# Two-stage transformer stack with differential attention, gated linear attention and Fourier mixing

A Trainium2 kernel in Tile, and a series of changes to it. Each change is traced through the code, then its result is given.

The kernel keeps the residual stream as eight [128, 512] tiles in SBUF and runs `block1` and then `block2`, the latter over a 512-column stream and a 256-column context stream. Projection weights arrive by DMA into the "raw" pool and are split into high and low parts, and each projection runs three matmuls per 128-row chunk, accumulated in a PSUM bank. In `mixer2`, `diff` computes differential attention per head into `don` and `dss`, `gla` runs a gated linear attention with a loop of seven levels, and `fourier` adds a third mixer; the results are joined and projected. TensorE does matmuls and transposes, ScalarE the activations, VectorE most elementwise work. Tracked dependencies on tiles order the engines, and each pool tag has a fixed number of slots that are taken at first write and given back after the last reader.

## The inputs

The reference program's inputs, by name, type and shape:

~~~text
x: float32 [1, 512, 1024]
norm1: float32 [2, 1024]
w_in: float32 [2, 1024, 5120]
b_gate: float32 [2, 2048]
w_br: float32 [2, 512, 1024]
w_o: float32 [2, 1024, 1024]
norm2: float32 [2, 1024]
w_up: float32 [2, 1024, 5632]
conv_w: float32 [2, 3, 2816]
conv_b: float32 [2, 2816]
w_down: float32 [2, 2816, 1024]
norm_f: float32 [1024]
c_2: float32 [1, 1024]
ctx_2: float32 [1, 256, 1024]
c_ctx_2: float32 [1024]
w_mod_2: float32 [2, 1024, 6144]
b_mod_2: float32 [2, 6144]
norm_g_2: float32 [2, 4, 1024]
w_in_2: float32 [2, 1024, 3584]
w_out_2: float32 [2, 1024, 1024]
hg_lb_logits_2: float32 [2, 2, 512]
hg_onorm_2: float32 [2, 128]
da_lambda_2: float32 [2, 4, 32]
da_subln_2: float32 [2, 64]
w_ffn_in_2: float32 [2, 1024, 5632]
w_ffn_out_2: float32 [2, 2816, 1024]
~~~

## The kernel

This version passes the check below. Parts that the changes do not touch are left out, as marked.

~~~python
import math
from contextlib import ExitStack
import numpy as np
import concourse.bacc as bacc
import concourse.bass as bass
import concourse.tile as tile
from concourse import mybir
F32 = mybir.dt.float32
F32R = mybir.dt.float32r
U8 = mybir.dt.uint8
AF = mybir.ActivationFunctionType
ALU = mybir.AluOpType
AX = mybir.AxisListType
PSUM = bass.MemoryType.PSUM
P = 128
D = 1024
T = 512
TC = 256
DEPTH = 2
KT = D // P
NEG = -1.0e30
EPS = 1e-6
FF = 2816
FGROUPS = ((0, 8), (8, 8), (16, 6))
class Split:
    def __init__(self, hi, lo):
        self.hi, self.lo = hi, lo
    def f32(self):
        return self.hi.bitcast(F32)
class Stream:
    def __init__(self, name, n, v, x):
        self.name, self.n, self.v, self.x, self.acc = name, n, v, x, None
class Net:
    def __init__(self, ctx, tc, io):
        self.tc, self.nc, self.io = tc, tc.nc, io
        pool = lambda name, bufs, **kw: ctx.enter_context(tc.tile_pool(name=name, bufs=bufs, **kw))
        self.pc = pool("const", 1)
        self.px = pool("resid", 1)
        self.praw = pool("raw", 3)
        self.pw = pool("wsplit", 2)
        self.ps = pool("tmp", 5)
        self.psm = pool("small", 4)
        self.n = 0
        self.consts()
    def nm(self, s):
        self.n += 1
        return f"{s}_{self.n}"
    def atile(self, name, shape=(P, 1024), dt=F32):
        return self.pa.tile(list(shape), dt, tag="A", name=self.nm(name))
    def gtile(self, name, shape=(P, 1024), dt=F32):
        return self.pg.tile(list(shape), dt, tag="G", name=self.nm(name))
    def pair(self, name, n=T, g=False):
        t = (self.gtile if g else self.atile)(name, (P, 2, n), F32R)
        return Split(t[:, 0, :], t[:, 1, :])
    def work(self, name, n=1024):
        return self.pk.tile([P, n], F32, tag="w", name=self.nm(name))
    def tmp(self, name, n=T, dt=F32):
        if n <= TC:
            return self.ps.tile([P, n], dt, tag="th", name=self.nm(name), bufs=4)
        return self.ps.tile([P, n], dt, tag="t", name=self.nm(name))
    def small(self, name, n=1):
        return self.psm.tile([P, n], F32, tag=f"s{n}", name=self.nm(name))
    def bank(self, tag="mm", n=512):
        pool = self.pp[tag] if tag in self.pp else self.pp["at"]
        return pool.tile([P, n], F32, tag="bank", name=self.nm(tag))
    def consts(self):
        nc, pc, io = self.nc, self.pc, self.io
        c = pc.tile([P, 3, P], F32, tag="cmat", name="cmat")
        nc.sync.dma_start(c, io["cmat"])
        self.ident, self.ones, self.smask = (c[:, i, :] for i in range(3))
        self.eps = pc.tile([P, 1], F32, tag="eps", name="eps")
        nc.vector.memset(self.eps, EPS)
        self.vec1 = pc.tile([P, io["vec1"].shape[1]], F32, tag="vec1", name="vec1")
        nc.sync.dma_start(self.vec1, io["vec1"])
    def weights(self, src, kt, cols):
        nc = self.nc
        step = max(1, 1024 // cols)
        out = []
        for k0 in range(0, kt, step):
            kn = min(step, kt - k0)
            hi = self.pw.tile([P, kn, cols], F32R, tag="whi", name=self.nm("whi"))
            lo = self.pw.tile([P, kn, cols], F32R, tag="wlo", name=self.nm("wlo"))
            raw = self.praw.tile([P, kn, cols], F32, tag="raw", name=self.nm("raw"))
            nc.sync.dma_start(raw, src[:, k0:k0 + kn, :])
            nc.scalar.copy(hi, raw)
            nc.vector.tensor_tensor(lo, raw, hi.bitcast(F32), ALU.subtract)
            out += [(hi[:, j, :], lo[:, j, :]) for j in range(kn)]
        return out
    def mm3(self, out, lh, ll, rh, rl, start, stop):
        mm = self.nc.tensor.matmul
        mm(out, lh, rh, start=start, stop=False)
        mm(out, lh, rl, start=False, stop=False)
        mm(out, ll, rh, start=False, stop=stop)
    def proj_t(self, out, w, c0, xs, start=True, stop=True):
        for k, x in enumerate(xs):
            hi, lo = w[k]
            self.mm3(out, hi[:, c0:c0 + P], lo[:, c0:c0 + P], x.hi, x.lo,
                     start and k == 0, stop and k == len(xs) - 1)
    def proj_n(self, out, w, c0, n, xs, t0):
        mm = self.nc.tensor.matmul
        last = len(xs) - 1
        for k, x in enumerate(xs):
            hi, lo = w[k]
            xh, xl = x.hi[:, t0:t0 + P], x.lo[:, t0:t0 + P]
            mm(out, xh, hi[:, c0:c0 + n], start=k == 0, stop=False)
            mm(out, xh, lo[:, c0:c0 + n], start=False, stop=False)
            mm(out, xl, hi[:, c0:c0 + n], start=False, stop=k == last)
    def split(self, dst, src, lo_src=None):
        nc = self.nc
        nc.scalar.copy(dst.hi, src)
        nc.vector.tensor_tensor(dst.lo, src, dst.f32(), ALU.subtract)
    def sumsq(self, acc, src, first, n=T):
        nc = self.nc
        if first:
            nc.scalar.square(acc, src)
        else:
            sq = self.tmp("sq", n)
            nc.scalar.square(sq, src)
            nc.vector.tensor_tensor(acc, acc, sq, ALU.add)
    def rstd_cols(self, acc, nb, dim):
        nc = self.nc
        ps = self.bank("ss")
        for b in range(nb):
            nc.tensor.matmul(ps[:, b:b + 1], acc[:, b * P:(b + 1) * P], self.ones[:, 0:1], start=True, stop=True)
        sd = self.small("sd", 4)
        nc.scalar.activation(sd[:, :nb], ps[:, :nb], AF.Sqrt, bias=self.eps, scale=1.0 / dim)
        r = self.small("r", 4)
        nc.vector.reciprocal(r[:, :nb], sd[:, :nb])
        return r
    def rstd_bcast(self, acc, nb, dim):
        nc = self.nc
        r = self.rstd_cols(acc, nb, dim)
        bc = self.bank("bc")
        for b in range(nb):
            dg = self.psm.tile([P, P], F32, tag="diag", name=self.nm("diag"), bufs=2)
            nc.vector.tensor_scalar(dg, self.ident, r[:, b:b + 1], None, ALU.mult)
            nc.tensor.matmul(bc[:, b * P:(b + 1) * P], self.ones, dg, start=True, stop=True)
        return bc, r
    def v1(self, l, name, i):
        off = VEC1[name] + l * VEC1_LAYER
        return self.vec1[:, off + i:off + i + 1]
    def gained(self, l, name, k):
        nc = self.nc
        h = self.pair("h")
        g = self.v1(l, name, k)
        nc.scalar.mul(h.hi, self.x[k], g)
        nc.vector.scalar_tensor_tensor(h.lo, self.x[k], g, h.f32(), ALU.mult, ALU.subtract)
        return h
    def token_factor(self, acc):
        bc, r = self.rstd_bcast(acc, 4, D)
        out = self.pv1.tile([P, T], F32, tag="fac", name=self.nm("fac"), bufs=1)
        self.nc.scalar.copy(out, bc)
        return out, r
    def scope(self, banks=None, **pools):
        st = ExitStack()
        for attr, (name, bufs) in pools.items():
            setattr(self, attr, st.enter_context(self.tc.tile_pool(name=self.nm(name), bufs=bufs)))
        if banks:
            self.pp = {t: st.enter_context(self.tc.tile_pool(name=self.nm(t), bufs=n, space=PSUM))
                       for t, n in banks.items()}
        return st
    def load_x(self):
        self.x = []
        for k in range(KT):
            x = self.px.tile([P, T], F32, tag=f"x{k}", name=f"x{k}")
            self.nc.sync.dma_start(x, self.io["xT"][k])
            self.x.append(x)
    def block1(self, layers):
        self.load_x()
        with self.scope(pa=("act", 16), pg=("gate", 8), pv1=("conv", 2)):
            for l in range(layers):
                with self.scope(pk=("work", 3), pv=("vals", 1), banks={"mm": 2, "sc": 3, "at": 2, "po": 1}):
                    acc = self.mixer1(l, None if l else "load")
                with self.scope(pmod=("mod", 2), banks={"mm": 6, "at": 2}):
                    self.ffn1(l, acc)
        return self.acc1
    def mixer1(self, l, first):
        nc, io = self.nc, self.io
        if first:
            self.acc1 = self.px.tile([P, T], F32, tag="acc", name=self.nm("acc"))
# ... lines 181 to 187 left out
        def proj_qk(c, n, scale):
            tiles = []
            for i in range(n):
                if i % 2 == 0:
                    t = self.atile("qk", (P, 2, T))
                w = self.weights(io["w_in_t"][l, c + i], KT, P)
                ps = self.bank()
                self.proj_t(ps, w, 0, hs)
                dst = t[:, i % 2, :]
                nc.vector.scalar_tensor_tensor(dst, ps, scale, fac, ALU.mult, ALU.mult)
                tiles.append(dst)
            return tiles
        vb = self.pv.tile([P, 4, 256], F32, tag="vb", name=self.nm("vb"))
# ... lines 201 to 211 left out
        va = [self.pv.tile([P, 12, 65], F32, tag=f"va{b}", name=self.nm("va")) for b in range(4)]
# ... lines 213 to 221 left out
        on = [[self.pv.tile([P, 256], F32, tag=f"o{m}{b}", name=self.nm("onat")) for b in range(4)] for m in range(2)]
# ... lines 223 to 253 left out
        acc = self.px.tile([P, T], F32, tag="acc", name=self.nm("acc"))
# ... lines 255 to 263 left out
    def after(self, ins, before):
        unwrap = lambda i: getattr(i, "ins", i)
        self.tc.add_manual_dep(unwrap(ins), unwrap(before).name,
                               mybir.DependencyInfo(mybir.DependencyClass.NoSync, mybir.DependencyReason.DATA),
                               reason="activation table")
    def ffn1(self, l, acc):
# ... lines 270 to 274 left out
        for gi, (f0, fn) in enumerate(FGROUPS):
            hid = []
            for f in range(f0, f0 + fn):
# ... lines 278 to 283 left out
                a = self.pv1.tile([P, T + 2], F32, tag="conv", name=self.nm("conv"))
# ... lines 285 to 298 left out
            if gi == len(FGROUPS) - 1:
                self.acc1 = self.px.tile([P, T], F32, tag="acc", name=self.nm("acc"))
# ... lines 301 to 324 left out
    def dsw(self, s, qa, ka, va, on):
        nc = self.nc
        bias0 = self.pv.tile([P, 256], F32, tag="bias0", name=self.nm("bias0"))
        nc.sync.dma_start(bias0, self.io["dswb"][s, :, 0:256])
        b12 = self.pk.tile([P, 1024], F32, tag="bias", name=self.nm("bias"), bufs=1)
        nc.sync.dma_start(b12, self.io["dswb"][s, :, 256:1280])
        for qi in range(4):
            kw = (qi + 1) * P
            s0 = self.tmp("s0")
            s12 = self.pk.tile([P, 1024], F32, tag="s12", name=self.nm("s12"), bufs=2)
# ... lines 335 to 368 left out
    def stick(self, h, qb, kb, vb, on):
        nc = self.nc
        j, r = h // 2, 64 * (h % 2)
        for qi in range(4):
# ... lines 373 to 379 left out
            g = self.pk.tile([P, T + 2], F32, tag="stay", name=self.nm("stay"), bufs=1)
# ... lines 381 to 389 left out
    def heads_t(self, on, name):
        out = []
        for j in range(2):
            pt = self.bank("at")
            for b in range(4):
                self.nc.tensor.transpose(pt[:, b * P:(b + 1) * P], on[b][:, j * P:(j + 1) * P], self.ident)
            o = self.pair(name)
            self.split(o, pt)
            out.append(o)
        return out
    def v2(self, name, i=0, n=1):
        return self.vec2[:, VEC2[name] + i:VEC2[name] + i + n]
    def setup2(self):
        nc, io = self.nc, self.io
        pc = self.pc
        self.vec2 = pc.tile([P, io["vec2"].shape[1]], F32, tag="vec2", name="vec2")
        nc.sync.dma_start(self.vec2, io["vec2"])
        self.mods = [[pc.tile([P, 48], F32, tag=f"mod{l}{v}", name=f"mod{l}{v}") for v in range(2)] for l in range(DEPTH)]
    def consts2(self):
        nc, io = self.nc, self.io
        pc = self.pcx
        self.masks = pc.tile([P, 7, P], U8, tag="masks", name="masks")
        with self.scope(pt=("masktmp", 1)):
            mf = self.pt.tile([P, 7, P], F32, tag="mf", name="mf")
            nc.sync.dma_start(mf, io["masks"])
            nc.gpsimd.tensor_copy(self.masks, mf)
        cm = pc.tile([P, 3, P], F32, tag="cmat2", name="cmat2")
# ... lines 417 to 422 left out
        rows = pc.tile([P, io["rows2"].shape[0]], F32, tag="rows", name="rows")
        nc.sync.dma_start(rows, io["rows2"].partition_broadcast(P))
        for l in range(DEPTH):
# ... lines 426 to 431 left out
            e = pc.tile([P, 2], F32, tag=f"lam{l}", name=f"lam{l}")
# ... lines 433 to 437 left out
            d = pc.tile([P, 1], F32, tag=f"lamd{l}", name=f"lamd{l}")
            nc.vector.tensor_scalar(d, e[:, 1:2], e[:, 0:1], init, ALU.subtract, ALU.subtract)
            self.neglam.append(d)
        lb = pc.tile([P, DEPTH, 8], F32, tag="lb", name="lb")
        self.half = pc.tile([P, DEPTH, 8], F32, tag="half", name="half")
        self.nhalf = pc.tile([P, DEPTH, 8], F32, tag="nhalf", name="nhalf")
        self.mid = pc.tile([P, DEPTH, 8], F32, tag="mid", name="mid")
        x0, x1 = self.v2("lb", 0, 8), self.v2("lb", 8, 8)
        m = self.small("lbm", 8)
        e = self.psm.tile([P, 2, 8], F32, tag="lbe", name="lbe")
# ... lines 448 to 458 left out
    def cond(self):
        nc = self.nc
        cs = []
        for v in range(2):
            c = self.pmod.tile([P, D], F32, tag=f"c{v}", name=self.nm("c"), bufs=1)
            nc.sync.dma_start(c, self.io["cond"][v].partition_broadcast(P))
            s = self.pmod.tile([P, D], F32, tag="junk", name=self.nm("junk"), bufs=1)
            nc.scalar.activation(s, c, AF.Sigmoid)
            nc.vector.tensor_tensor(c, c, s, ALU.mult)
            cs.append(c)
        return cs
    def modulation(self, l):
        nc = self.nc
        cs = self.cond()
        for j in range(48):
            w = self.pmod.tile([P, D], F32, tag="w", name=self.nm("wmod"), bufs=2)
            nc.sync.dma_start(w, self.io["w_mod"][l, j])
            junk = self.pmod.tile([P, D], F32, tag="junk", name=self.nm("junk"), bufs=1)
# ... lines 477 to 485 left out
    def adaln(self, st, m, sc, sh, alloc):
# ... lines 487 to 489 left out
        for k in range(KT):
# ... lines 491 to 495 left out
            else:
                nc.scalar.activation(y, y, AF.Identity, bias=shift, scale=scale)
            h = alloc(k)
            self.split(h, y)
            hs.append(h)
        return hs
    def acc_tile(self, st):
        if st.name == "l":
            return self.px.tile([P, T], F32, tag="acc", name=self.nm("acc"))
        return self.pcx.tile([P, TC], F32, tag="accc", name=self.nm("acc"))
    def residual(self, st, acc, ys, m, gate):
        nc, n = self.nc, st.n
        bc, _ = self.rstd_bcast(acc, n // P, D)
        st.acc = self.acc_tile(st)
        for k in range(KT):
            t = self.tmp("r", n)
            nc.vector.tensor_tensor(t, ys[k], bc[:, :n], ALU.mult)
            nc.vector.scalar_tensor_tensor(st.x[k], t, m[:, 8 * gate + k:8 * gate + k + 1], st.x[k], ALU.mult, ALU.add)
            self.sumsq(st.acc, st.x[k], k == 0, n)
    def pairs(self, pool, tag, name, n, bufs=None):
        box = {}
        per = T // n
        def alloc(k):
            j = k % per
            if j == 0:
                box["t"] = pool.tile([P, per, 2, n], F32R, tag=tag, name=self.nm(name), **({"bufs": bufs} if bufs else {}))
            return Split(box["t"][:, j, 0, :], box["t"][:, j, 1, :])
        return alloc
    def etile(self, name, shape, dt=F32):
        return self.pe.tile(list(shape), dt, tag="E", name=self.nm(name))
    def evac(self, i, dst, src):
        if i % 2:
            self.nc.vector.tensor_copy(dst, src)
        else:
            self.nc.scalar.copy(dst, src)
    def proj2(self, l, i, hs, n, bank="mm"):
        w = self.weights(self.io["w_in2t"][l, i], KT, P)
        ps = self.bank(bank)
        self.proj_t(ps[:, :n], w, 0, hs)
        return ps[:, :n]
    def natural(self, l, st, hs, first, out, scale=1.0):
        nc = self.nc
        for i in range(out[0].shape[1] // 256):
            w = self.weights(self.io["w_in2n"][l, first + i], KT, 256)
            for b, o in enumerate(out):
                ps = self.bank()
                self.proj_n(ps[:, :256], w, 0, 256, hs, b * P)
                dst = o[:, 256 * i:256 * (i + 1)]
                if b % 2:
                    nc.vector.tensor_scalar(dst, ps[:, :256], scale, None, ALU.mult)
                else:
                    nc.scalar.mul(dst, ps[:, :256], scale)
    def mixers2(self, l, st, sc, hl, full):
        ml, mc = self.mods[l]
        lat = lambda: self.adaln(st, ml, 1, 0, self.pairs(self.ph, "H", "h", T))
        if full:
            hc = self.adaln(sc, mc, 1, 0, self.pairs(self.ph, "H", "hc", TC))
            self.diff_in(l, sc, hc, True)
            self.mixer2(l, sc, hc, sc, mc)
            hl = lat()
            self.diff_in(l, st, hl, True)
        else:
            self.diff_in(l, st, hl, True)
            hc = self.adaln(sc, mc, 1, 0, self.gpairs("hc"))
            self.diff_in(l, sc, hc, False)
            v = self.values(l, sc, hc)
            for h in range(4):
                self.states(l, sc, h, hc, v)
        nxt = (lambda: self.adaln(sc, mc, 4, 3, self.gpairs("hc"))) if full else None
        return self.mixer2(l, st, hl, sc, ml, nxt)
    def gpairs(self, name):
        box = {}
        def alloc(k):
            if k % 2 == 0:
                box["t"] = self.ttile(("FF", "KK", "QQ", "tree")[k // 2], (P, 2, 2, TC), F32R)
            return Split(box["t"][:, k % 2, 0, :], box["t"][:, k % 2, 1, :])
        return alloc
    def ttile(self, tag, shape, dt=F32):
        return self.pt.tile(list(shape), dt, tag=tag, name=self.nm(tag))
    def values(self, l, st, hs):
        nb = st.n // P
        t = self.pq.tile([P, nb, 512], F32, tag="v", name=self.nm("v"))
        v = [t[:, b, :] for b in range(nb)]
        self.natural(l, st, hs, 0, v, 0.5)
        return v
    def mixer2(self, l, st, hs, sc, m, nxt=None):
        nc, io, n = self.nc, self.io, st.n
        don = self.pq.tile([P, n // P, 256], F32, tag="don", name=self.nm("don"))
        dss = self.psm.tile([P, 4, 4], F32, tag="dss", name=self.nm("dss"))
        v = self.values(l, st, hs)
        og = []
        self.diff(l, st, sc, 0, don, dss)
        for h in range(4):
            if h < 3:
                self.diff(l, st, sc, h + 1, don, dss)
            og.append(self.gla(l, st, sc, h, hs, v))
        ut = self.fourier_in(l, st, hs)
        cat = self.pairs(self.ph, "H", "cat", n)
        da = self.diff_out(l, st, don, dss, cat)
        fo = self.fourier(l, st, ut, cat)
        hg = []
        for h in range(4):
            hg.append(cat(h))
            self.split(hg[h], og[h])
        cat = da + fo + hg
        out = nxt() if nxt else None
        per = 1024 // n
        acc = self.acc_tile(st)
        ys = []
        for i in range(KT):
# ... lines 606 to 608 left out
            if i % per == 0:
                t = self.etile("y", (P, per, n))
            ys.append(t[:, i % per, :])
            self.evac(i, ys[i], ps[:, :n])
            self.sumsq(acc, ys[i], i == 0, n)
        self.residual(st, acc, ys, m, 2)
        return out
    def view(self, a, off, *dims):
        return bass.AP(a.tensor, a.offset + off, [list(a.ap[0])] + [list(d) for d in dims])
    def gate_tanh(self, l, h, d, hs, n):
        t = self.pq.tile([P, n], F32, tag=f"th{d}", name=self.nm("th"))
        self.nc.scalar.activation(t, self.proj2(l, 4 + 4 * d + h, hs, n), AF.Tanh, scale=0.5)
        c = 4 * d + h
        return [t] + [x[:, l, c:c + 1] for x in (self.half, self.nhalf, self.mid)]
    def silu2(self, dst, ps, n):
        t = self.tmp("si", n)
        self.nc.scalar.activation(t, ps, AF.Tanh, scale=0.5)
        self.nc.vector.scalar_tensor_tensor(dst, t, 1.0, ps, ALU.add, ALU.mult)
    def state(self, st, h, kx, v):
        nc, mm = self.nc, self.nc.tensor.matmul
        if h == 0:
            st.states = self.pcx.tile([P, 4, 2, P], F32, tag="states", name=self.nm("states"))
        pt = self.bank("at")
        for i in range(4):
            nc.tensor.transpose(pt[:, i * P:(i + 1) * P], kx[:, i // 2, (i % 2) * P:(i % 2 + 1) * P], self.ident)
        kT = self.tmp("kT")
        nc.scalar.copy(kT, pt)
        ps = self.bank("at")
        for i in range(4):
            mm(ps[:, (i // 2) * P:(i // 2 + 1) * P], kT[:, i * P:(i + 1) * P], v[i % 2][:, h * P:(h + 1) * P],
               start=i % 2 == 0, stop=i % 2 == 1)
        nc.vector.tensor_copy(st.states[:, h, :, :], ps[:, 0:2 * P].rearrange("p (d v) -> p d v", d=2))
    def states(self, l, st, h, hs, v):
        nc, n = self.nc, st.n
        kx = self.pq.tile([P, 2, n], F32, tag="X2", name=self.nm("X2"))
        for d in range(2):
            t, half, nhalf, mid = self.gate_tanh(l, h, d, hs, n)
            g = self.tmp("g", n + 1)
            nc.gpsimd.memset(g[:, 0:1], 1.0)
            nc.vector.tensor_scalar(g[:, 1:n + 1] if d else g[:, n:0:-1], t, half, mid, ALU.mult, ALU.add)
            nc.vector.tensor_scalar(t, t, nhalf, half, ALU.mult, ALU.add)
            c = self.tmp("c", n)
            nc.vector.tensor_tensor_scan(c, g[:, 0:n], g[:, 0:n], 1.0, ALU.mult, ALU.bypass)
            nc.vector.tensor_tensor(kx[:, d, :], t, c if d else c[:, ::-1], ALU.mult)
        self.state(st, h, kx, v)
    def gla(self, l, st, sc, h, hs, v):
        nc, n = self.nc, st.n
        nb = n // P
        mm = nc.tensor.matmul
        ctx = st.name == "c"
        pq = self.pq
        F, K, Q = (self.ttile(t, (P, 2, n)) for t in ("FF", "KK", "QQ"))
        for d in range(2):
            t, half, nhalf, mid = self.gate_tanh(l, h, d, hs, n)
            nc.vector.tensor_scalar(F[:, 1 - d, :], t, half, mid, ALU.mult, ALU.add)
            nc.vector.tensor_scalar(K[:, d, :], t, nhalf, half, ALU.mult, ALU.add)
        q = pq.tile([P, n], F32, tag="q", name=self.nm("q"))
        self.silu2(q, self.proj2(l, h, hs, n), n)
        sg = pq.tile([P, n], F32, tag="sg", name=self.nm("sg"), bufs=2)
        self.silu2(sg, self.proj2(l, 18 + h, hs, n), n)
        nc.vector.tensor_tensor(Q, F, q.unsqueeze(1).broadcast_to([P, 2, n]), ALU.mult)
        A = pq.tile([P, n], F32, tag="As", name=self.nm("As"), bufs=2)
        nc.vector.tensor_tensor(A, K[:, 0, :], K[:, 1, :], ALU.add)
        S = pq.tile([P, n], F32, tag="S", name=self.nm("S"))
        ps = self.bank("lev")
        for c in range(nb):
            cs = slice(c * P, (c + 1) * P)
            mm(ps[:, cs], A[:, cs], q[:, cs], start=True, stop=True)
        nc.scalar.copy(S, ps[:, :n])
        tree = self.ttile("tree", (P, 2 * n))
        T_, to = F.rearrange("p d t -> p (d t)"), 0
        Kf, Qf = K[:, 0, :], Q[:, 0, :]
        def up(m, keys, queries, T_, to):
            nt, np_ = n // m, n // (2 * m)
            if queries:
                x = self.view(Qf, 0, [n + m, 2], [2 * m, np_], [1, m])
                nc.vector.tensor_tensor(x, x, self.view(T_, 1, [nt - 1, 2], [2, np_], [0, m]), ALU.mult)
            if keys:
                x = self.view(Kf, 0, [n + m, 2], [2 * m, np_], [1, m])
                nc.vector.tensor_tensor(x, x, self.view(T_, nt + 1, [-nt - 1, 2], [2, np_], [0, m]), ALU.mult)
            if np_ > 1:
                o = tree[:, to:to + nt].rearrange("p (d t) -> p d t", d=2)
                nc.vector.tensor_tensor(o, self.view(T_, 0, [nt, 2], [2, np_]), self.view(T_, 1, [nt, 2], [2, np_]), ALU.mult)
                return tree[:, to:to + nt], to + nt
            return None, to
        for i in range(7):
            m = 1 << i
            np_ = n // (2 * m)
            A = pq.tile([P, n], F32, tag="As", name=self.nm("As"), bufs=2)
            nc.scalar.copy(self.view(A, 0, [m, 2], [2 * m, np_], [1, m]), self.view(Kf, 0, [n + m, 2], [2 * m, np_], [1, m]))
            ps = self.bank("lev")
            for c in range(nb):
                mm(ps[:, c * P:(c + 1) * P], A[:, c * P:(c + 1) * P],
                   self.view(Qf, c * P, [2 * m, 64 // m], [n + m, 2], [1, m]), start=True, stop=True)
            c3 = lambda a: a.rearrange("p (c t) -> p c t", c=nb)
            nc.vector.copy_predicated(c3(S), self.masks[:, i, :].unsqueeze(1).broadcast_to([P, nb, P]), c3(ps[:, :n]))
            T_, to = up(m, True, True, T_, to)
        blk = lambda x, d, c: x[:, d, c * P:(c + 1) * P]
        ps = self.bank("lev")
        for i in range(nb):
            mm(ps[:, i * P:(i + 1) * P], blk(K, i % 2, i), blk(Q, 1 - i % 2, i ^ 1), start=True, stop=True)
        X1 = pq.tile([P, n], F32, tag="X1", name=self.nm("X1"))
        nc.scalar.copy(X1, ps[:, :n])
        T_, to = up(P, True, not ctx, T_, to)
        if ctx:
            self.state(st, h, K, v)
        else:
            X2 = pq.tile([P, 2, n], F32, tag="X2", name=self.nm("X2"))
            for j in range(2):
                ps = self.bank("lev")
                for i in range(2):
                    mm(ps[:, i * 256:(i + 1) * 256], blk(K, j, 2 * j + i), Q[:, 1 - j, 256 * (1 - j):256 * (2 - j)],
                       start=True, stop=True)
                nc.scalar.copy(X2[:, j, :], ps)
            up(2 * P, False, True, T_, to)
        po = self.bank("lev")
        ss = self.small("hss", 4)
        o = self.tmp("o", n)
        for j in range(nb):
            cs = slice(j * P, (j + 1) * P)
# ... lines 729 to 734 left out
            for i, (a, b) in enumerate(terms):
                mm(po[:, cs], a, b, start=i == 0, stop=i == len(terms) - 1)
            nc.scalar.activation(o[:, cs], po[:, cs], AF.Square, accum_out=ss[:, j:j + 1])
        r = self.small("hr", 4)
        nc.scalar.activation(r[:, :nb], ss[:, :nb], AF.Sqrt, bias=self.eps, scale=1.0 / P)
        nc.vector.reciprocal(r[:, :nb], r[:, :nb])
        pt = self.bank("at")
        for j in range(nb):
            cs = slice(j * P, (j + 1) * P)
            nc.vector.tensor_scalar(o[:, cs], po[:, cs], r[:, j:j + 1], None, ALU.mult)
            nc.tensor.transpose(pt[:, cs], o[:, cs], self.ident)
        if h % 2 == 0:
            self.og = self.etile("og", (P, 2, n))
        og = self.og[:, h % 2, :]
        nc.vector.scalar_tensor_tensor(og, pt[:, :n], self.onorm[l], sg, ALU.mult, ALU.mult)
        return og
    def diff_in(self, l, st, hs, queries):
        nc, n = self.nc, st.n
        nb = n // P
        lat = st.name == "l"
        pool = self.pq if lat else self.pcx
        nm = lambda s: f"{s}{st.name}"
        st.dk = pool.tile([P, 2, n], F32, tag=nm("dk"), name=self.nm("dk"))
        st.dv = pool.tile([P, nb, 256], F32, tag=nm("dv"), name=self.nm("dv"))
        if queries:
            st.dq = self.pq.tile([P, 2, n], F32, tag="dq", name=self.nm("dq"))
        if lat:
            cs = self.etile("rope", (P, 2, T))
            nc.sync.dma_start(cs, self.io["rope"])
        for first, dst, scale in [(14, st.dk, 1.0)] + ([(12, st.dq, 32.0 ** -0.5)] if queries else []):
            for i in range(2):
                ps = self.proj2(l, first + i, hs, n)
                if not lat:
                    nc.scalar.mul(dst[:, i, :], ps, scale)
                    continue
                raw = self.tmp("raw")
                nc.scalar.mul(raw, ps, scale)
                pr = self.bank("at")
                nc.tensor.matmul(pr, self.rot, raw, start=True, stop=True)
                t = self.tmp("rs")
                nc.vector.tensor_tensor(t, cs[:, 1, :], pr, ALU.mult)
                nc.vector.tensor_tensor(raw, raw, cs[:, 0, :], ALU.mult)
                nc.vector.tensor_tensor(dst[:, i, :], raw, t, ALU.add)
        self.natural(l, st, hs, 2, [st.dv[:, b, :] for b in range(nb)])
    def diff(self, l, st, sc, h, don, ss):
        nc, n = self.nc, st.n
        nb = n // P
        mm = nc.tensor.matmul
        both = [st, sc] if st is not sc else [st]
        nk = sum(s.n for s in both)
        vals = [s.dv[:, b, :] for s in both for b in range(s.n // P)]
        j = h // 2
        for b in range(nb):
            es = []
            den = self.small("den", 2)
            for m_ in range(2):
                r0 = 64 * (h % 2) + 32 * m_
                ps = self.bank("ds", 1024)
                k0 = 0
                for s in both:
                    mm(ps[:, k0:k0 + s.n], st.dq[r0:r0 + 32, j, b * P:(b + 1) * P], s.dk[r0:r0 + 32, j, :], start=True, stop=True)
                    k0 += s.n
                nm = self.small("nm")
                nc.vector.tensor_reduce(nm, ps[:, :nk], AX.X, ALU.max, negate=True)
                e = self.etile("e", (P, nk))
                nc.scalar.activation(e, ps[:, :nk], AF.Exp, bias=nm, accum_out=den[:, m_:m_ + 1])
                es.append(e)
            rd = self.small("rd", 2)
            nc.vector.reciprocal(rd, den)
            f = self.small("ratio")
            nc.vector.tensor_scalar(f, den[:, 0:1], rd[:, 1:2], self.neglam[l], ALU.mult, ALU.mult)
            nc.vector.scalar_tensor_tensor(es[0], es[1], f, es[0], ALU.mult, ALU.add)
            po = self.bank("at")
            nkb = nk // P
            step = 3 if nkb == 6 else 4
            for c0 in range(0, nkb, step):
                kn = min(step, nkb - c0)
                pt = self.bank("at")
                for i in range(kn):
                    nc.tensor.transpose(pt[:, i * P:(i + 1) * P], es[0][:, (c0 + i) * P:(c0 + i + 1) * P], self.ident)
                wT = self.tmp("wT")
                self.evac(c0, wT[:, :kn * P], pt[:, :kn * P])
                for i in range(kn):
                    mm(po[:, 0:64], wT[:, i * P:(i + 1) * P], vals[c0 + i][:, h * 64:(h + 1) * 64],
                       start=c0 + i == 0, stop=c0 + i == nkb - 1)
            o = don[:, b, h * 64:(h + 1) * 64]
            nc.vector.tensor_scalar(o, po[:, 0:64], rd[:, 0:1], None, ALU.mult)
            sq = self.small("dsq", 64)
            nc.scalar.activation(sq, o, AF.Square, accum_out=ss[:, b, h:h + 1])
    def diff_out(self, l, st, don, ss, cat):
        nc, n = self.nc, st.n
        nb = n // P
        r = self.psm.tile([P, 4, 4], F32, tag="dr", name=self.nm("dr"))
        nc.scalar.activation(r[:, :nb, :], ss[:, :nb, :], AF.Sqrt, bias=self.eps, scale=1.0 / 64)
        nc.vector.reciprocal(r[:, :nb, :], r[:, :nb, :])
        d4 = don.rearrange("p b (h d) -> p b h d", h=4)
        nc.vector.tensor_tensor(d4, d4, r[:, :nb, :].unsqueeze(3).broadcast_to([P, nb, 4, 64]), ALU.mult)
        out = []
        for i in range(2):
            pt = self.bank("at")
            for b in range(nb):
                nc.tensor.transpose(pt[:, b * P:(b + 1) * P], don[:, b, i * P:(i + 1) * P], self.ident)
            d = cat(i)
            nc.scalar.mul(d.hi, pt[:, :n], self.subln[l])
            nc.vector.scalar_tensor_tensor(d.lo, pt[:, :n], self.subln[l], d.f32(), ALU.mult, ALU.subtract)
            out.append(d)
        return out
    def fourier_in(self, l, st, hs):
        n = st.n
        ut = self.etile("u", (P, 2, n))
        for i in range(2):
            self.evac(i, ut[:, i, :], self.proj2(l, 16 + i, hs, n))
        return ut
    def fourier(self, l, st, ut, cat):
        nc, n = self.nc, st.n
        nb = n // P
        mm = nc.tensor.matmul
        ps = [self.bank("lev") for _ in range(2)]
        for b in range(nb):
            tab = self.etile("dft", (P, 2, n))
            nc.sync.dma_start(tab, self.io[f"dft{n}"][b])
            pf = self.bank("at")
            for i in range(2):
                mm(pf[:, 256 * i:256 * (i + 1)], ut[:, i, b * P:(b + 1) * P], self.cdsd, start=True, stop=True)
            fr = self.tmp("fr")
            self.evac(b, fr, pf)
            for i in range(2):
                for j in range(2):
                    mm(ps[i][:, :n], fr[:, 256 * i + P * j:256 * i + P * (j + 1)], tab[:, j, :],
                       start=b == 0 and j == 0, stop=b == nb - 1 and j == 1)
        out = []
        for i in range(2):
            p_ = cat(i)
            self.split(p_, ps[i][:, :n])
            out.append(p_)
        return out
    def ffns2(self, l, st, sc, hc, full):
        ml, mc = self.mods[l]
        hl = self.adaln(st, ml, 4, 3, self.pairs(self.ph, "H", "h", T))
        if full:
            yc = [self.etile("yc", (P, 4, TC)) for i in range(KT // 4)]
            yc = [t[:, j, :] for t in yc for j in range(4)]
            self.ffn2(l, sc, hc, yc, 0, None)
        yl = [self.etile("yl", (P, 2, T)) for i in range(KT // 2)]
        yl = [t[:, j, :] for t in yl for j in range(2)]
        acc = self.acc_tile(st)
# ... lines 881 to 883 left out
        if not full:
            return None
        hl = self.adaln(st, self.mods[l + 1][0], 1, 0, self.pairs(self.ph, "H", "h", T))
        acc = self.acc_tile(sc)
# ... lines 888 to 891 left out
    def ffn2(self, l, st, hs, ys, g, acc):
# ... lines 893 to 895 left out
        for f in range(f0, f0 + fn):
            wg = self.weights(io["w_fi"][l, f], KT, P)
            pg = self.bank()
            self.proj_t(pg[:, :n], wg, 0, hs)
            s = self.tmp("silu", n)
            nc.scalar.activation(s, pg[:, :n], AF.Silu)
            wu = self.weights(io["w_fi"][l, 22 + f], KT, P)
# ... lines 903 to 905 left out
            t = self.pf.tile([P, 2, n], F32R, tag="hid", name=self.nm("hid"))
            hd = Split(t[:, 0, :], t[:, 1, :])
            self.split(hd, s)
            hid.append(hd)
        for i in range(KT):
            w = self.weights(io["w_fo"][l, 8 * g + i][:, :fn, :], fn, P)
# ... lines 912 to 919 left out
    def final_norm1(self, acc):
        nc = self.nc
        bc, _ = self.rstd_bcast(acc, 4, D)
        st = Stream("l", T, 0, self.x)
        st.acc = self.acc_tile(st)
        for k in range(KT):
            nc.vector.scalar_tensor_tensor(self.x[k], self.x[k], self.v2("norm_f", k), bc, ALU.mult, ALU.mult)
            self.sumsq(st.acc, self.x[k], k == 0)
        return st
    def load_ctx(self):
        xs = []
        st = Stream("c", TC, 1, xs)
        st.acc = self.acc_tile(st)
        for k in range(KT):
            x = self.pcx.tile([P, TC], F32, tag=f"xc{k}", name=f"xc{k}")
            self.nc.sync.dma_start(x, self.io["cT"][k])
            xs.append(x)
            self.sumsq(st.acc, x, k == 0, TC)
        return st
    def block2(self, st):
        with self.scope(pcx=("ctx", 1), psm=("small2", 4)):
            self.consts2()
            sc = self.load_ctx()
            with self.scope(pe=("wide", 6), ph=("hidden", 8), pt=("gates", 1)):
                hl = None
                for l in range(DEPTH):
                    full = l < DEPTH - 1
                    with self.scope(pq=("mixer", 1), banks={"mm": 2, "ds": 1, "lev": 2, "at": 2}):
                        hc = self.mixers2(l, st, sc, hl, full)
                    with self.scope(pf=("ffn", 8), banks={"mm": 6, "at": 2}):
                        hl = self.ffns2(l, st, sc, hc, full)
    def store(self, name, tiles):
        for k, t in enumerate(tiles):
            self.nc.sync.dma_start(self.io[name][k], t)
# ... lines 954 to 963 left out
def cols(v, n):
    return np.ascontiguousarray(v.reshape(n, P).T)
def chunks(w, kt, n):
    c = w.shape[1] // n
    return np.ascontiguousarray(w.reshape(kt, P, c, n).transpose(2, 1, 0, 3))
# ... lines 969 to 981 left out
def layout(a):
# ... lines 983 to 1000 left out
    def down(w):
        out = []
        for f0, fn in FGROUPS:
            c = chunks(w[f0 * P:(f0 + fn) * P], fn, P)
            if fn < 8:
                c = np.concatenate([c, np.zeros((8, P, 8 - fn, P), c.dtype)], axis=2)
            out.append(c)
        return np.concatenate(out)
# ... lines 1009 to 1016 left out
    vec += [np.tile(a["da_subln_2"].T, (2, 1))]
# ... lines 1018 to 1020 left out
    def win2(l):
        w = chunks(a["w_in_2"][l], KT, P)
        pick = list(range(0, 4)) + list(range(12, 20)) + list(range(20, 24)) + [26, 27] + list(range(8, 12))
        return w[pick]
# ... lines 1025 to 1031 left out
def tables2():
# ... lines 1033 to 1039 left out
    R = np.zeros((P, P), np.float32)
# ... lines 1041 to 1067 left out
    return m
def body(tc, io, upto=None):
    with ExitStack() as ctx:
        net = Net(ctx, tc, io)
        net.setup2()
        acc = net.block1(1 if upto == "l0" else DEPTH)
        if upto != "l0":
            with net.scope(banks={"at": 2}):
                st = net.final_norm1(acc)
            net.block2(st)
        net.store("out", net.x)
def program(m, upto=None):
    nc = bacc.Bacc("TRN2", target_bir_lowering=False, num_devices=1)
    io = {n: nc.dram_tensor(n, v.shape, mybir.dt.from_np(v.dtype), kind="ExternalInput").ap() for n, v in m.items()}
    io["out"] = nc.dram_tensor("out", (KT, P, T), F32, kind="ExternalOutput").ap()
    with tile.TileContext(nc) as tc:
        body(tc, io, upto)
    return nc
def kernel(**inputs):
    from concourse.bass_utils import run_bass_kernel_spmd
    m = layout({k: np.asarray(v) for k, v in inputs.items()})
    r = run_bass_kernel_spmd(program(m), [m], core_ids=[0])
    return np.ascontiguousarray(r.results[0]["out"].reshape(D, T).T)[None]
~~~

## The check

Each version is built for the chip and then run in the instruction-level simulator with its race detector on. The run must end, and the outputs must be finite and agree with the reference within bounds. A version can fail by a data race (a PSUM bank conflict among them), a semaphore race, a deadlock, NaN or inf, wrong values, a read of memory that it has not written, or a refusal by the build. The simulator fills memory that was never written with NaN and refuses most reads of bytes that still belong to an earlier tile. Tile gives a tile its slot at its first write; tiles of one tag take their slots in the order in which the code first writes them, while other ready work may be reordered; a deadlock over slots is found when the kernel is built.

## Change 1, to the kernel above

~~~diff
--- before.py
+++ after.py
@@ -584,10 +584,8 @@
         dss = self.psm.tile([P, 4, 4], F32, tag="dss", name=self.nm("dss"))
         v = self.values(l, st, hs)
         og = []
-        self.diff(l, st, sc, 0, don, dss)
         for h in range(4):
-            if h < 3:
-                self.diff(l, st, sc, h + 1, don, dss)
+            self.diff(l, st, sc, h, don, dss)
             og.append(self.gla(l, st, sc, h, hs, v))
         ut = self.fourier_in(l, st, hs)
         cat = self.pairs(self.ph, "H", "cat", n)
~~~

The change drops the early call of `diff` for head 0, so each pass of the head loop in `mixer2` now runs `diff` for head `h` directly before `gla` for that head. Two things are to be checked: whether all four heads' columns of `don` and `dss` are written before `diff_out` reads them, and whether the "E" and "at" tiles obtain slots in the new order.

In `mixer2` each pass of `for h in range(4)` now calls `self.diff(l, st, sc, h, don, dss)`. Its loop `for b in range(nb)` writes `don[:, b, h * 64:(h + 1) * 64]` and, through `accum_out=ss[:, b, h:h + 1]`, one column of `dss`. Four heads of 64 columns fill all 256 columns of `don` per block and all four columns of `dss` in rows `:nb`. `diff_out` reads `ss[:, :nb, :]` and `don`, stands after the loop, and is ordered behind those writes by the data it reads.

Tag "E" has six slots. A block of `diff` holds two `e` tiles, and `gla` opens one `og` tile at h = 0 and one at h = 2, so head 3 reaches 2 + 2 = 4. Tag "at" has two slots. For `nkb` = 6 a block first writes `pt`, then `po`, then a second `pt`; the first `pt` was copied into `wT` before `po` was written, so two are held. `tensor_scalar` reads `po` out before `gla` writes an "at" bank.

Verdict: it passes the check.

Result: the version passed the check.

## Change 2, on top of change 1

~~~diff
--- before.py
+++ after.py
@@ -20,6 +20,7 @@
 KT = D // P
 NEG = -1.0e30
 EPS = 1e-6
+AHEAD = 2
 FF = 2816
 FGROUPS = ((0, 8), (8, 8), (16, 6))
 class Split:
@@ -584,9 +585,16 @@
         dss = self.psm.tile([P, 4, 4], F32, tag="dss", name=self.nm("dss"))
         v = self.values(l, st, hs)
         og = []
+        steps = [(h, b) for h in range(4) for b in range(n // P)]
+        ahead = AHEAD * n // T
+        for h, b in steps[:ahead]:
+            self.diff(l, st, sc, h, b, don, dss)
+        steps = steps[ahead:]
         for h in range(4):
-            self.diff(l, st, sc, h, don, dss)
-            og.append(self.gla(l, st, sc, h, hs, v))
+            for part in self.gla(l, st, sc, h, hs, v):
+                if steps:
+                    self.diff(l, st, sc, *steps.pop(0), don, dss)
+            og.append(self.og[:, h % 2, :])
         ut = self.fourier_in(l, st, hs)
         cat = self.pairs(self.ph, "H", "cat", n)
         da = self.diff_out(l, st, don, dss, cat)
@@ -701,6 +709,8 @@
             c3 = lambda a: a.rearrange("p (c t) -> p c t", c=nb)
             nc.vector.copy_predicated(c3(S), self.masks[:, i, :].unsqueeze(1).broadcast_to([P, nb, P]), c3(ps[:, :n]))
             T_, to = up(m, True, True, T_, to)
+            if i % 2:
+                yield
         blk = lambda x, d, c: x[:, d, c * P:(c + 1) * P]
         ps = self.bank("lev")
         for i in range(nb):
@@ -745,7 +755,6 @@
             self.og = self.etile("og", (P, 2, n))
         og = self.og[:, h % 2, :]
         nc.vector.scalar_tensor_tensor(og, pt[:, :n], self.onorm[l], sg, ALU.mult, ALU.mult)
-        return og
     def diff_in(self, l, st, hs, queries):
         nc, n = self.nc, st.n
         nb = n // P
@@ -774,7 +783,7 @@
                 nc.vector.tensor_tensor(raw, raw, cs[:, 0, :], ALU.mult)
                 nc.vector.tensor_tensor(dst[:, i, :], raw, t, ALU.add)
         self.natural(l, st, hs, 2, [st.dv[:, b, :] for b in range(nb)])
-    def diff(self, l, st, sc, h, don, ss):
+    def diff(self, l, st, sc, h, b, don, ss):
         nc, n = self.nc, st.n
         nb = n // P
         mm = nc.tensor.matmul
@@ -782,43 +791,42 @@
         nk = sum(s.n for s in both)
         vals = [s.dv[:, b, :] for s in both for b in range(s.n // P)]
         j = h // 2
-        for b in range(nb):
-            es = []
-            den = self.small("den", 2)
-            for m_ in range(2):
-                r0 = 64 * (h % 2) + 32 * m_
-                ps = self.bank("ds", 1024)
-                k0 = 0
-                for s in both:
-                    mm(ps[:, k0:k0 + s.n], st.dq[r0:r0 + 32, j, b * P:(b + 1) * P], s.dk[r0:r0 + 32, j, :], start=True, stop=True)
-                    k0 += s.n
-                nm = self.small("nm")
-                nc.vector.tensor_reduce(nm, ps[:, :nk], AX.X, ALU.max, negate=True)
-                e = self.etile("e", (P, nk))
-                nc.scalar.activation(e, ps[:, :nk], AF.Exp, bias=nm, accum_out=den[:, m_:m_ + 1])
-                es.append(e)
-            rd = self.small("rd", 2)
-            nc.vector.reciprocal(rd, den)
-            f = self.small("ratio")
-            nc.vector.tensor_scalar(f, den[:, 0:1], rd[:, 1:2], self.neglam[l], ALU.mult, ALU.mult)
-            nc.vector.scalar_tensor_tensor(es[0], es[1], f, es[0], ALU.mult, ALU.add)
-            po = self.bank("at")
-            nkb = nk // P
-            step = 3 if nkb == 6 else 4
-            for c0 in range(0, nkb, step):
-                kn = min(step, nkb - c0)
-                pt = self.bank("at")
-                for i in range(kn):
-                    nc.tensor.transpose(pt[:, i * P:(i + 1) * P], es[0][:, (c0 + i) * P:(c0 + i + 1) * P], self.ident)
-                wT = self.tmp("wT")
-                self.evac(c0, wT[:, :kn * P], pt[:, :kn * P])
-                for i in range(kn):
-                    mm(po[:, 0:64], wT[:, i * P:(i + 1) * P], vals[c0 + i][:, h * 64:(h + 1) * 64],
-                       start=c0 + i == 0, stop=c0 + i == nkb - 1)
-            o = don[:, b, h * 64:(h + 1) * 64]
-            nc.vector.tensor_scalar(o, po[:, 0:64], rd[:, 0:1], None, ALU.mult)
-            sq = self.small("dsq", 64)
-            nc.scalar.activation(sq, o, AF.Square, accum_out=ss[:, b, h:h + 1])
+        es = []
+        den = self.small("den", 2)
+        for m_ in range(2):
+            r0 = 64 * (h % 2) + 32 * m_
+            ps = self.bank("ds", 1024)
+            k0 = 0
+            for s in both:
+                mm(ps[:, k0:k0 + s.n], st.dq[r0:r0 + 32, j, b * P:(b + 1) * P], s.dk[r0:r0 + 32, j, :], start=True, stop=True)
+                k0 += s.n
+            nm = self.small("nm")
+            nc.vector.tensor_reduce(nm, ps[:, :nk], AX.X, ALU.max, negate=True)
+            e = self.etile("e", (P, nk))
+            nc.scalar.activation(e, ps[:, :nk], AF.Exp, bias=nm, accum_out=den[:, m_:m_ + 1])
+            es.append(e)
+        rd = self.small("rd", 2)
+        nc.vector.reciprocal(rd, den)
+        f = self.small("ratio")
+        nc.vector.tensor_scalar(f, den[:, 0:1], rd[:, 1:2], self.neglam[l], ALU.mult, ALU.mult)
+        nc.vector.scalar_tensor_tensor(es[0], es[1], f, es[0], ALU.mult, ALU.add)
+        po = self.bank("at")
+        nkb = nk // P
+        step = 3 if nkb == 6 else 4
+        for c0 in range(0, nkb, step):
+            kn = min(step, nkb - c0)
+            pt = self.bank("at")
+            for i in range(kn):
+                nc.tensor.transpose(pt[:, i * P:(i + 1) * P], es[0][:, (c0 + i) * P:(c0 + i + 1) * P], self.ident)
+            wT = self.tmp("wT")
+            self.evac(c0, wT[:, :kn * P], pt[:, :kn * P])
+            for i in range(kn):
+                mm(po[:, 0:64], wT[:, i * P:(i + 1) * P], vals[c0 + i][:, h * 64:(h + 1) * 64],
+                   start=c0 + i == 0, stop=c0 + i == nkb - 1)
+        o = don[:, b, h * 64:(h + 1) * 64]
+        nc.vector.tensor_scalar(o, po[:, 0:64], rd[:, 0:1], None, ALU.mult)
+        sq = self.small("dsq", 64)
+        nc.scalar.activation(sq, o, AF.Square, accum_out=ss[:, b, h:h + 1])
     def diff_out(self, l, st, don, ss, cat):
         nc, n = self.nc, st.n
         nb = n // P
~~~

The change makes `diff` handle one block per call and turns `gla` into a generator that yields after odd levels, with `mixer2` running one queued block at each yield. Two things are to be checked: whether `self.og[:, h % 2, :]` names the finished output of head `h` when appended, and whether `steps` is empty after the last head for both values of `n`.

The `for part in self.gla(...)` loop runs the generator to its end, so the code behind the last `yield` has written `self.og[:, h % 2, :]` before `og.append` takes it. An even head opens a new `og` tile and the odd head fills its second half. That place holds.

The generator yields under `if i % 2` with i in 0..6, that is at 1, 3 and 5: three per head, twelve over four heads. For n = 256 there are 8 steps, `ahead` is 1, and 7 remain, so twelve yields suffice. For n = 512 there are 16 steps, `ahead` is 2, and 14 remain; twelve are popped, and (3, 2) and (3, 3) never run.

No other line writes `dss[:, 2, 3]`, `dss[:, 3, 3]` or the matching `don` columns before `diff_out` reads them. `diff_out` first reads `ss[:, :nb, :]` with nb = 4 in the Sqrt activation, over bytes still belonging to whatever tile held them earlier. The gap in `don` is met later, because its multiply needs `r`.

Verdict: it reads memory that it has not written, or goes out of bounds.

Result: the version read memory that it had not written, or went out of bounds.

~~~text
RuntimeError: Attempt to read data for sbuf tensor dss_2863_14426 (id: 2142) accessed memory that's potentially conflicting with
  - hid_2097_11014 (line 50, 
~~~

## Change 3, on top of change 1

~~~diff
--- before.py
+++ after.py
@@ -36,7 +36,7 @@
         pool = lambda name, bufs, **kw: ctx.enter_context(tc.tile_pool(name=name, bufs=bufs, **kw))
         self.pc = pool("const", 1)
         self.px = pool("resid", 1)
-        self.praw = pool("raw", 3)
+        self.praw = pool("raw", 4)
         self.pw = pool("wsplit", 2)
         self.ps = pool("tmp", 5)
         self.psm = pool("small", 4)
@@ -55,8 +55,6 @@
     def work(self, name, n=1024):
         return self.pk.tile([P, n], F32, tag="w", name=self.nm(name))
     def tmp(self, name, n=T, dt=F32):
-        if n <= TC:
-            return self.ps.tile([P, n], dt, tag="th", name=self.nm(name), bufs=4)
         return self.ps.tile([P, n], dt, tag="t", name=self.nm(name))
     def small(self, name, n=1):
         return self.psm.tile([P, n], F32, tag=f"s{n}", name=self.nm(name))
~~~

The change gives the "raw" pool a fourth buffer and moves temporaries of at most `TC` columns from tag "th" into tag "t". Two things are to be checked: whether the five slots of "t" suffice for all temporaries live together, in code order, when streams of `TC` columns run, and whether SBUF holds the larger `praw` beside the other pools in every scope.

Tag "t" has the five slots of the "tmp" pool. With 256 columns `sumsq` holds one `sq`, `silu2` one `si`, `ffn2` one `silu`, and `residual` one `r`, whose last read stands before the `sumsq` call. In `states`, `g` has 257 columns and was already in "t"; `c` now joins it, which makes two, and the scan that writes `c` is the last reader of `g`. `kT` in `state` and `o` in `gla` are each alone: `kT` is consumed by matmuls before `o` is first written. Two of five slots is the most these functions hold in code order, so no first write waits on a later one.

A raw tile holds `kn * cols` floats with `step = max(1, 1024 // cols)`, that is at most 8 x 128 or 4 x 256 floats, 4 KiB per partition. The fourth buffer adds 4 KiB. Tag "th" had `bufs=4` of 256 floats, 4 x 1 KiB, and it vanishes. Both pools are opened in `__init__` and stay open throughout, so the sum is unchanged and every inner scope finds the same bytes free as in the printed kernel.

Verdict: it passes the check.

Result: the version passed the check.

## Change 4, on top of change 1

~~~diff
--- before.py
+++ after.py
@@ -660,9 +660,9 @@
             t, half, nhalf, mid = self.gate_tanh(l, h, d, hs, n)
             nc.vector.tensor_scalar(F[:, 1 - d, :], t, half, mid, ALU.mult, ALU.add)
             nc.vector.tensor_scalar(K[:, d, :], t, nhalf, half, ALU.mult, ALU.add)
-        q = pq.tile([P, n], F32, tag="q", name=self.nm("q"))
+        q = self.tmp("q", n)
         self.silu2(q, self.proj2(l, h, hs, n), n)
-        sg = pq.tile([P, n], F32, tag="sg", name=self.nm("sg"), bufs=2)
+        sg = pq.tile([P, n], F32, tag="sg", name=self.nm("sg"))
         self.silu2(sg, self.proj2(l, 18 + h, hs, n), n)
         nc.vector.tensor_tensor(Q, F, q.unsqueeze(1).broadcast_to([P, 2, n]), ALU.mult)
         A = pq.tile([P, n], F32, tag="As", name=self.nm("As"), bufs=2)
@@ -673,7 +673,7 @@
             cs = slice(c * P, (c + 1) * P)
             mm(ps[:, cs], A[:, cs], q[:, cs], start=True, stop=True)
         nc.scalar.copy(S, ps[:, :n])
-        tree = self.ttile("tree", (P, 2 * n))
+        tree = pq.tile([P, 2 * n], F32, tag="tree", name=self.nm("tree"))
         T_, to = F.rearrange("p d t -> p (d t)"), 0
         Kf, Qf = K[:, 0, :], Q[:, 0, :]
         def up(m, keys, queries, T_, to):
~~~

The change takes `q` in `gla` from `tmp`, gives `sg` a single slot, and allocates `tree` in the mixer pool instead of the gates pool. Two things are to be checked: whether `q` keeps its shared temporary slot until its last read without blocking other temporaries, and whether the mixer pool with its own `tree` fits beside the "tree" tag that `gpairs` still uses.

In `gla` the first `silu2` writes its own temporary, and the instruction that last reads it writes `q`. The second `silu2` takes one more temporary, then the `Q` multiply and the `S` matmuls read `q`. That is two held at once, from five slots of "t" at n = 512 or four of "th" at n = 256. Counted as held until `gla` ends, `q` still leaves four and three, and `kT` and `o` follow one after the other. No `diff` runs inside `gla`. The single `sg` slot is written once per head and last read by the `og` instruction ending that same call, before the next head's `sg` is written.

In the mixer pool `q` gives back 512 floats, 2 KiB per partition, and the second `sg` buffer another 2 KiB. The new `tree` of 2 x 512 floats takes 4 KiB, so the pool keeps its size. In the gates pool `gpairs` still requests "tree" as 2 x 2 x 256 floats, 4 KiB, the size that tag had. The "tmp" slots already had 512 and 256 columns, so nothing grows.

Verdict: it passes the check.

Result: the version passed the check.

## Change 5, on top of change 1

~~~diff
--- before.py
+++ after.py
@@ -20,6 +20,7 @@
 KT = D // P
 NEG = -1.0e30
 EPS = 1e-6
+AHEAD = 2
 FF = 2816
 FGROUPS = ((0, 8), (8, 8), (16, 6))
 class Split:
@@ -584,9 +585,16 @@
         dss = self.psm.tile([P, 4, 4], F32, tag="dss", name=self.nm("dss"))
         v = self.values(l, st, hs)
         og = []
+        steps = [(h, b) for h in range(4) for b in range(n // P)]
+        ahead = AHEAD * n // T
+        for h, b in steps[:ahead]:
+            self.diff(l, st, sc, h, b, don, dss)
+        steps = steps[ahead:]
         for h in range(4):
-            self.diff(l, st, sc, h, don, dss)
-            og.append(self.gla(l, st, sc, h, hs, v))
+            for part in self.gla(l, st, sc, h, hs, v):
+                if steps:
+                    self.diff(l, st, sc, *steps.pop(0), don, dss)
+            og.append(self.og[:, h % 2, :])
         ut = self.fourier_in(l, st, hs)
         cat = self.pairs(self.ph, "H", "cat", n)
         da = self.diff_out(l, st, don, dss, cat)
@@ -676,6 +684,7 @@
         tree = self.ttile("tree", (P, 2 * n))
         T_, to = F.rearrange("p d t -> p (d t)"), 0
         Kf, Qf = K[:, 0, :], Q[:, 0, :]
+        yield
         def up(m, keys, queries, T_, to):
             nt, np_ = n // m, n // (2 * m)
             if queries:
@@ -701,6 +710,8 @@
             c3 = lambda a: a.rearrange("p (c t) -> p c t", c=nb)
             nc.vector.copy_predicated(c3(S), self.masks[:, i, :].unsqueeze(1).broadcast_to([P, nb, P]), c3(ps[:, :n]))
             T_, to = up(m, True, True, T_, to)
+            if i % 2:
+                yield
         blk = lambda x, d, c: x[:, d, c * P:(c + 1) * P]
         ps = self.bank("lev")
         for i in range(nb):
@@ -745,7 +756,6 @@
             self.og = self.etile("og", (P, 2, n))
         og = self.og[:, h % 2, :]
         nc.vector.scalar_tensor_tensor(og, pt[:, :n], self.onorm[l], sg, ALU.mult, ALU.mult)
-        return og
     def diff_in(self, l, st, hs, queries):
         nc, n = self.nc, st.n
         nb = n // P
@@ -774,7 +784,7 @@
                 nc.vector.tensor_tensor(raw, raw, cs[:, 0, :], ALU.mult)
                 nc.vector.tensor_tensor(dst[:, i, :], raw, t, ALU.add)
         self.natural(l, st, hs, 2, [st.dv[:, b, :] for b in range(nb)])
-    def diff(self, l, st, sc, h, don, ss):
+    def diff(self, l, st, sc, h, b, don, ss):
         nc, n = self.nc, st.n
         nb = n // P
         mm = nc.tensor.matmul
@@ -782,43 +792,42 @@
         nk = sum(s.n for s in both)
         vals = [s.dv[:, b, :] for s in both for b in range(s.n // P)]
         j = h // 2
-        for b in range(nb):
-            es = []
-            den = self.small("den", 2)
-            for m_ in range(2):
-                r0 = 64 * (h % 2) + 32 * m_
-                ps = self.bank("ds", 1024)
-                k0 = 0
-                for s in both:
-                    mm(ps[:, k0:k0 + s.n], st.dq[r0:r0 + 32, j, b * P:(b + 1) * P], s.dk[r0:r0 + 32, j, :], start=True, stop=True)
-                    k0 += s.n
-                nm = self.small("nm")
-                nc.vector.tensor_reduce(nm, ps[:, :nk], AX.X, ALU.max, negate=True)
-                e = self.etile("e", (P, nk))
-                nc.scalar.activation(e, ps[:, :nk], AF.Exp, bias=nm, accum_out=den[:, m_:m_ + 1])
-                es.append(e)
-            rd = self.small("rd", 2)
-            nc.vector.reciprocal(rd, den)
-            f = self.small("ratio")
-            nc.vector.tensor_scalar(f, den[:, 0:1], rd[:, 1:2], self.neglam[l], ALU.mult, ALU.mult)
-            nc.vector.scalar_tensor_tensor(es[0], es[1], f, es[0], ALU.mult, ALU.add)
-            po = self.bank("at")
-            nkb = nk // P
-            step = 3 if nkb == 6 else 4
-            for c0 in range(0, nkb, step):
-                kn = min(step, nkb - c0)
-                pt = self.bank("at")
-                for i in range(kn):
-                    nc.tensor.transpose(pt[:, i * P:(i + 1) * P], es[0][:, (c0 + i) * P:(c0 + i + 1) * P], self.ident)
-                wT = self.tmp("wT")
-                self.evac(c0, wT[:, :kn * P], pt[:, :kn * P])
-                for i in range(kn):
-                    mm(po[:, 0:64], wT[:, i * P:(i + 1) * P], vals[c0 + i][:, h * 64:(h + 1) * 64],
-                       start=c0 + i == 0, stop=c0 + i == nkb - 1)
-            o = don[:, b, h * 64:(h + 1) * 64]
-            nc.vector.tensor_scalar(o, po[:, 0:64], rd[:, 0:1], None, ALU.mult)
-            sq = self.small("dsq", 64)
-            nc.scalar.activation(sq, o, AF.Square, accum_out=ss[:, b, h:h + 1])
+        es = []
+        den = self.small("den", 2)
+        for m_ in range(2):
+            r0 = 64 * (h % 2) + 32 * m_
+            ps = self.bank("ds", 1024)
+            k0 = 0
+            for s in both:
+                mm(ps[:, k0:k0 + s.n], st.dq[r0:r0 + 32, j, b * P:(b + 1) * P], s.dk[r0:r0 + 32, j, :], start=True, stop=True)
+                k0 += s.n
+            nm = self.small("nm")
+            nc.vector.tensor_reduce(nm, ps[:, :nk], AX.X, ALU.max, negate=True)
+            e = self.etile("e", (P, nk))
+            nc.scalar.activation(e, ps[:, :nk], AF.Exp, bias=nm, accum_out=den[:, m_:m_ + 1])
+            es.append(e)
+        rd = self.small("rd", 2)
+        nc.vector.reciprocal(rd, den)
+        f = self.small("ratio")
+        nc.vector.tensor_scalar(f, den[:, 0:1], rd[:, 1:2], self.neglam[l], ALU.mult, ALU.mult)
+        nc.vector.scalar_tensor_tensor(es[0], es[1], f, es[0], ALU.mult, ALU.add)
+        po = self.bank("at")
+        nkb = nk // P
+        step = 3 if nkb == 6 else 4
+        for c0 in range(0, nkb, step):
+            kn = min(step, nkb - c0)
+            pt = self.bank("at")
+            for i in range(kn):
+                nc.tensor.transpose(pt[:, i * P:(i + 1) * P], es[0][:, (c0 + i) * P:(c0 + i + 1) * P], self.ident)
+            wT = self.tmp("wT")
+            self.evac(c0, wT[:, :kn * P], pt[:, :kn * P])
+            for i in range(kn):
+                mm(po[:, 0:64], wT[:, i * P:(i + 1) * P], vals[c0 + i][:, h * 64:(h + 1) * 64],
+                   start=c0 + i == 0, stop=c0 + i == nkb - 1)
+        o = don[:, b, h * 64:(h + 1) * 64]
+        nc.vector.tensor_scalar(o, po[:, 0:64], rd[:, 0:1], None, ALU.mult)
+        sq = self.small("dsq", 64)
+        nc.scalar.activation(sq, o, AF.Square, accum_out=ss[:, b, h:h + 1])
     def diff_out(self, l, st, don, ss, cat):
         nc, n = self.nc, st.n
         nb = n // P
~~~

The change makes `diff` handle one block per call and turns `gla` into a generator that yields once before its levels and after odd levels, with `mixer2` running a queued block at each yield. Two things are to be checked: whether the yields empty `steps` for both values of `n`, and whether "E", "t" and "at" tiles of the interleaved calls always obtain slots.

Each `gla` yields once after `Kf, Qf` are set and again after levels 1, 3 and 5, so four heads give sixteen yields. For n = 512 there are 16 steps, `ahead` is 2, and the 14 left are gone at the second yield of head 3. For n = 256 there are 8 steps, `ahead` is 1, and the 7 left are gone at the third yield of head 1; `if steps:` skips the remaining yields. Every (h, b) pair is thus written before `diff_out` reads `don` and `dss`.

At a yield `gla` holds "E" slots only through `og` tiles, one during heads 1 and 2 and two during head 3. A block adds two `e` tiles, so four of six are used. No "t" tile of `gla` is open there: both `silu2` temporaries have been read, and `kT` and `o` come after the loop, so the block's `wT` finds five slots. No "at" bank is open either, because `state` and the final `pt` also stand after the loop. The block's `po` and one `pt` use both banks, and `tensor_scalar` empties `po` before `gla` resumes.

Verdict: it passes the check.

Result: the version passed the check.

## Change 6, on top of change 5

~~~diff
--- before.py
+++ after.py
@@ -710,8 +710,6 @@
             c3 = lambda a: a.rearrange("p (c t) -> p c t", c=nb)
             nc.vector.copy_predicated(c3(S), self.masks[:, i, :].unsqueeze(1).broadcast_to([P, nb, P]), c3(ps[:, :n]))
             T_, to = up(m, True, True, T_, to)
-            if i % 2:
-                yield
         blk = lambda x, d, c: x[:, d, c * P:(c + 1) * P]
         ps = self.bank("lev")
         for i in range(nb):
~~~

The change removes the yield inside the level loop of `gla`, leaving the one before the loop as the point where `mixer2` runs a queued `diff` block. Two things are to be checked: whether every block of `don` and `dss` is written before `diff_out` reads them, and whether the tiles `gla` holds at its yield leave `diff` the slots it needs.

With the yield in the level loop gone, each `gla` yields once, before `def up`, so the four heads give four yields. `mixer2` pops one step per yield. Layer 0 has `full` true, and `mixers2` calls `self.mixer2(l, sc, hc, sc, mc)` first, with n = 256: 8 steps, `ahead` = 1, 7 queued, 4 popped. Blocks (0, 0) to (2, 0) run; (2, 1), (3, 0) and (3, 1) never do.

Only `diff` writes `dss`, so `dss[:, 1, 2]`, `dss[:, 0, 3]` and `dss[:, 1, 3]` stay unwritten. `diff_out` then runs Sqrt over `ss[:, :nb, :]` with nb = 2, which covers all three, on bytes that still belong to an earlier tile. The missing `don` columns are read afterwards, since their multiply needs `r`. The 512-column stream would lack 14 - 4 = 10 blocks, but its `mixer2` call comes later.

The slots at the yield are sound: `gla` holds at most two `og` tiles of "E" and no "at" bank, and a block needs two `e` tiles and two "at" banks. The unwritten `dss` decides.

Verdict: it reads memory that it has not written, or goes out of bounds.

Result: the version read memory that it had not written, or went out of bounds.

~~~text
RuntimeError: Attempt to read data for sbuf tensor dss_2371_12244 (id: 1786) accessed memory that's potentially conflicting with
  - hid_2097_11014 (line 50, 
~~~
